# A change to a kernel

A Trainium2 kernel in Tile. Each change is traced through the code before it is run; then its result is given, and at the end why.

## The inputs

From the reference program:

~~~python
D_MODEL = 1024
BATCH = 1
SEQ = 256
DEPTH = 1
N_MIXERS = 4
EPS = 1e-6
CONV_WIDTH = 31
HGRN_EXPAND = 128
HGRN_HEADS = D_MODEL // HGRN_EXPAND
HGRN_CHUNK = 64
POOL_WINDOWS = (2, 4, 8, 16)
POOL_GROUPS = len(POOL_WINDOWS)
POOL_DIM = D_MODEL // POOL_GROUPS
SB_HEADS = 16
SB_HEAD_DIM = D_MODEL // SB_HEADS
SB_BLOCK = 128
MOE_GROUPS = 4
MOE_EXPERTS_PER_GROUP = 8
MOE_EXPERTS = MOE_GROUPS * MOE_EXPERTS_PER_GROUP
MOE_TOP_K = 2
MOE_HIDDEN = D_MODEL // 2
MOE_BLOCK = 128
DEPTH_2 = 2
N_A = DEPTH_2 // 2
N_B = DEPTH_2 - N_A
H_A = 16
NOPE_A = 64
ROPE_A = 32
V_A = 64
Q_LORA = 768
KV_LORA = 256
WIDTH_A = H_A * V_A
QBLOCK = 128
H_B = 16
HD_B = 64
WIDTH_B = H_B * HD_B
MOBA_BLOCK = 256
MOBA_TOPK = 3
QCHUNK = 8
THETA = 10000.0
LN_EPS = 1e-5
RMS_EPS = 1e-6
ALPHA = (2 * DEPTH_2) ** 0.25
BETA = (8 * DEPTH_2) ** (-0.25)
_drawn_inputs = setup_inputs
def setup_inputs(seed=0):
    out = dict(first_inputs(seed))
    for name, value in second_inputs(seed + 1).items():
        if name != "x":
            out[name + "_2"] = value
    return out
def setup_inputs(seed=0):
    import zlib
    import numpy as np
    out = dict(_drawn_inputs(seed))
    spreads = {}
    factors = {'ada_b': 3.007,
     'norm_mix_g': 5.403,
     'conv_b_in': 8.0,
     'conv_b_dw': 7.356,
     'conv_ln_g': 4.909,
     'conv_ln_b': 6.692,
     'moe_b_rg': 8.0,
     'moe_b_re': 8.0,
     'mla_q_norm_2': 8.0,
     'mla_kv_norm_2': 8.0}
    for name, (base, spread) in spreads.items():
        noise = np.random.default_rng([zlib.crc32(name.encode()), seed]).standard_normal(out[name].shape)
        drawn = base * np.exp(spread * noise) if base else spread * noise
        out[name] = __import__('jax').numpy.asarray(drawn.astype(out[name].dtype))
    for name, factor in factors.items():
        out[name] = (out[name] * factor).astype(out[name].dtype)
    return out
~~~

## The kernel

This version passes the check below. Parts that the changes do not touch are left out, as marked.

~~~python
from contextlib import ExitStack
import concourse.bass as bass
import concourse.tile as tile
from concourse import mybir
F32 = mybir.dt.float32
F32R = mybir.dt.float32r
I32 = mybir.dt.int32
AF = mybir.ActivationFunctionType
OP = mybir.AluOpType
AX = mybir.AxisListType
P = 128
T = 256
NT = 2
D = 1024
KD = 8
E = 32
NS = E - 1
FIXED = 4
FH = 512
CAP = 64
TAPS = 31
PADL = 31
UW = PADL + T
VW = 284
EPS = 1e-6
NH = 16
QL = 768
KVL = 256
RD = 32
ALPHA = 4.0 ** 0.25
LN_EPS = 1e-5
BIG = 1.0e30
V_C, V_AB, V_MIX, V_FFN, V_BIN, V_BDW, V_LNG, V_LNB, V_QN, V_KN, V_FIN = 0, 8, 56, 64, 72, 88, 96, 104, 112, 118, 120
V_ROWS = 128
W_LG, W_LB = 0, 8
# ... lines 36 to 38 left out
CONV_PE = (4, 5, 6, 7)
VV_N = (1, 2)
VV_ACT = [(n, b) for n in VV_N for b in range(4)]
WSP = 4
HALVED = (3,)
ADA_AT = (2, 3)
CONV = ((0,), (4,), (1,), (5,), (6,), (2, 3), (7,))
PRE = 1
LAST_CUT = 4
RING_A = 3
RING_B = 3
RING_D_AT = (1, 2)
RING_D = 2
OVF_AT = 20
TC_ACT = (1,3,5,7)
SPLIT_AHEAD = 2
TC_FIRST = 3
TC_TAGS = ("pt", "pt", "sc2", "sc3")
KR_ACT = 1
KN_ACT = (1, 3)
ROT_Q = ("pj","sc3")
ROT_KV = ("pj", "sc0", "sc3", "sc1")
ROT_Q0 = ("pj", "pj")
ROT_OUT = ("pj", "pj", "sc0", "sc1")
ROT_B = ("pj", "pj", "sc0", "sc1")
QC_ACT = (0,1)
SPLIT_FIRST = 2
SPLIT_EARLY = 2
GATE_A = ()
GATE_B = (0, 1)
OUT_A = 4, 1
OUT_B = 4, 2
WARM = 3
SPLIT_WAIT = 2
FIN_ACT = ((0, 1), (1, 0))
CQ_FIRST = 2
def pieces():
    out = []
    def add(shape, *key):
        out.append((key, shape))
    def add_ada(v):
        for h in range(2):
            add((KD, 512), "ada", v * D + h * 512)
# ... lines 82 to 92 left out
    def add_moe(e, part):
        add(((KD, FH), (KD, FH), (4, D))[part], "moe", e, part)
# ... lines 95 to 117 left out
PIECES, WO_AT, MOE_FROM, MOE_TO = pieces()
class Weights:
    def __init__(self, nc, pools, ahead):
        self.nc, self.pools, self.ahead = nc, pools, ahead
        self.src, self.tiles, self.nload, self.nget, self.cap = [], [], 0, 0, 1 << 30
        self.named, self.cuts = {}, {}
    def add(self, ap, shape, pool=None):
        if pool is None:
            pool = self.pools.pop(0)
            self.pools.append(pool)
        self.src.append((ap, shape, pool))
    def fill(self, upto):
        while self.nload < min(upto, self.cap, len(self.src)):
            ap, shape, pool = self.src[self.nload]
            if callable(ap):
                ap = ap()
            n = 1
            for s in shape:
                n *= s
            t = self.named.get(pool, pool).tile([P, 4096], F32, name="w", tag="w")
            v = t[:, :n]
            if len(shape) == 2:
                v = v.rearrange("p (a b) -> p a b", a=shape[0])
            elif len(shape) == 3:
                v = v.rearrange("p (a b c) -> p a b c", a=shape[0], b=shape[1])
            h = n // self.cuts.get(self.nload, 1)
            for i in range(0, n, h):
                self.nc.sync.dma_start(t[:, i:i + h], ap[:, i:i + h])
            self.tiles.append(v)
            self.nload += 1
    def peek(self, n):
        self.fill(self.nget + n + 1)
        return self.tiles[self.nget + n]
    def get(self):
        i = self.nget
        self.fill(i + 1 + self.ahead)
        self.nget += 1
        t = self.tiles[i]
        self.tiles[i] = None
        return t
def build(tc, A, out, dbg=None, stop=None):
# ... lines 159 to 161 left out
    PSUM = bass.MemoryType.PSUM
    def dump(name, t):
        if name in dbg:
            nc.sync.dma_start(dbg[name], t)
    def mm(o, l, r, start, stop):
        ins = nc.tensor.matmul(o, l, r, start=start, stop=stop)
        if pe_order:
            tc.keep_in_program_order(ins)
        return ins
    def tr(o, i):
        ins = nc.tensor.transpose(o, i, ident)
        if pe_order:
            tc.keep_in_program_order(ins)
    pe_order = []
    const = ctx.enter_context(tc.tile_pool(name="const", bufs=1))
    ring_a = ctx.enter_context(tc.tile_pool(name="ring_a", bufs=RING_A))
    ctxR, ctxE = ExitStack(), ExitStack()
    ring_b = ctxR.enter_context(tc.tile_pool(name="ring_b", bufs=RING_B))
# ... lines 180 to 187 left out
    W = Weights(nc, order, 2 * (RING_A + RING_B))
    slot_expert = {}
    def expert_weights(i, n):
        if i not in slot_expert:
            slot_expert.clear()
            slot_expert[i] = nc.values_load(eidx[0:1, i:i + 1], engines=[mybir.EngineType.SP], min_val=i, max_val=i + 1,
                                            skip_runtime_bounds_check_because="an index and a comparison's result")
        return A["moe"][bass.ds(slot_expert[i], 1), n].rearrange("o p n -> p (o n)")
    flat, at = A["wst"], 0
# ... lines 197 to 215 left out
    rt = ctxR.enter_context(tc.tile_pool(name="rt", bufs=1))
    ctxH = ExitStack()
    hx = ctxH.enter_context(tc.tile_pool(name="hx", bufs=1, side="right"))
    pre = ctxB.enter_context(tc.tile_pool(name="pre", bufs=1))
    cst = const.tile([P, C_SEL], F32, name="cst")
    cstp = pre.tile([P, C_N - C_SEL], F32, name="cstp")
    vec = pre.tile([P, V_ROWS], F32, name="vec")
    vecl = const.tile([P, V_ROWS - V_QN], F32, name="vecl")
    x2 = pre.tile([P, NT, D], F32, name="x2")
    vraw = pre.tile([P, P], F32, name="vraw")
# ... lines 226 to 233 left out
    ones = pre.tile([P, P], F32, name="ones")
    nc.vector.memset(ones, 1.0)
    mean1 = pre.tile([P, P], F32, name="mean1")
    nc.vector.memset(mean1, 1.0 / D)
    crep = pre.tile([P, KD, 32], F32, name="crep")
    nident = pre.tile([P, P], F32R, name="nident")
    nc.vector.tensor_scalar(nident, ident, -1.0, None, op0=OP.mult)
    modc = const.tile([P, 48], F32, name="modc")
    zeros = pre.tile([P, 74], F32, name="zeros")
    nc.vector.memset(zeros, 0.0)
    aff = const.tile([P, 2, KD], F32, name="aff")
    small = const.tile([P, 16], F32, name="small")
    expn = const.tile([P, 8], F32, name="expn")
    nc.gpsimd.memset(expn, -0.5)
    def rsqrt(dst, ss, scale, eps):
        n = dst.shape[-1]
        nc.vector.tensor_scalar(dst, ss, scale, eps, op0=OP.mult, op1=OP.add)
        return nc.gpsimd.tensor_tensor(out=dst, in0=dst, in1=expn[:, :n], op=OP.pow)
    def split(hi, lo, src, eng=None):
        a = nc.scalar.copy(hi, src)
        return a, (eng or nc.vector).tensor_sub(lo, src, hi.bitcast(F32))
    def scaled_split(hi, lo, src, g):
        a = nc.scalar.activation(hi, src, AF.Identity, scale=g)
        return a, nc.vector.scalar_tensor_tensor(lo, src, g, hi.bitcast(F32), op0=OP.mult, op1=OP.subtract)
    def ada_steps(pt, w, ks, bias=None):
        for k in ks:
            j = k % 4
            if k >= 4 and bias is not None:
                r = V_AB + bias + j
                mm(pt[32 * j:32 * j + 32, P * j:P * j + P], ident[:, r:r + 1].to_broadcast([P, 32]), vraw, False, False)
            mm(pt[32 * j:32 * j + 32, :], crep[:, k, :], w[:, k, :], k < 4, k >= 4)
    def ada_sums(psp, w, bias=None):
        pt = psp.tile([P, 512], F32, name="adp", tag="adp")
        ada_steps(pt, w, range(KD), bias)
        return pt
    def ada_part(psp, pool, ps=None, bias=None):
        pt = ada_sums(psp, W.get(), bias)
        if ps is None:
            ps = pool.tile([P, 512], F32, name="ads", tag="ads")
        nc.scalar.copy(ps, pt)
        return ps
    def ada_cols(v, psp, pool):
        for h in range(2):
            ps = ada_part(psp, pool)
            pc = psp.tile([P, 4, 4, 32], F32, name="adc", tag="adc")
            for q in range(4):
                nc.tensor.transpose(pc[:, q].rearrange("p j r -> p (j r)"), ps[:, P * q:P * q + P], ident)
            c = slice(8 * v + 4 * h, 8 * v + 4 * h + 4)
            nc.vector.reduce_sum(modc[:, c], pc[:, :, :, 0], axis=AX.X)
            nc.vector.tensor_add(modc[:, c], modc[:, c], vec[:, V_AB + 8 * v + 4 * h:V_AB + 8 * v + 4 * h + 4])
    wk = ctxB.enter_context(tc.tile_pool(name="wk", bufs=2))
    ctxP = ExitStack()
    xy = ctxP.enter_context(tc.tile_pool(name="xy", bufs=1))
    ctxV = ExitStack()
    cv = ctxV.enter_context(tc.tile_pool(name="cv", bufs=1))
    ctxS = ExitStack()
    wsp = ctxS.enter_context(tc.tile_pool(name="wsp", bufs=WSP))
    psA = ctxB.enter_context(tc.tile_pool(name="psA", bufs=1, space=PSUM))
    psU = ctxB.enter_context(tc.tile_pool(name="psU", bufs=2, space=PSUM))
    wr = pre.tile([P, KD, 36], F32, name="wr")
    br = pre.tile([P, 36], F32, name="br")
    wdw = pre.tile([P, KD, TAPS], F32, name="wdw")
    pv = psU.tile([P, P], F32, name="pv", tag="tp")
# ... lines 297 to 307 left out
    sq = xy.tile([P, D], F32, name="sq", tag="up")
    st = pre.tile([P, 8], F32, name="st")
# ... lines 310 to 312 left out
    xn = xy.tile([P, NT, D], F32, name="xn", tag="y")
    for t in range(NT):
        nc.vector.tensor_scalar(xn[:, t, :], x2[:, t, :], st[:, 2 + t:3 + t], None, op0=OP.mult)
    def transpose_k(src, k):
        pt = psU.tile([P, T], F32, name="pt", tag="tp")
        for t in range(NT):
            nc.tensor.transpose(pt[:, P * t:P * t + P], src[:, t, P * k:P * k + P], ident)
        return pt
    ada_cols(1, psA, wk)
    xT = xy.tile([P, KD, T], F32, name="xT", tag="up")
# ... lines 323 to 328 left out
    def halves(w, c0):
        ws = []
        for i in range(2):
            wh = wsp.tile([P, 4, P], F32R, name="wh", tag="wh")
            wl = wsp.tile([P, 4, P], F32R, name="wl", tag="wl")
            split(wh, wl, w[:, 4 * i:4 * i + 4, c0:c0 + P])
            ws.append((wh, wl))
        return ws
    first = halves(W.peek(2), 0)
    ada_cols(0, psA, wk)
    hh = hx.tile([P, KD, T], F32R, name="hh")
    hl = hx.tile([P, KD, T], F32R, name="hl")
# ... lines 341 to 345 left out
    y = xy.tile([P, KD, T], F32, name="y", tag="y")
    def uproj(w, c0, ws=None):
        ws = ws or halves(w, c0)
        pu = psU.tile([P, T], F32, name="pu", tag="pu")
        n = 0
        for k in range(KD):
            wh, wl = ws[k // 4]
            for l, r in ((wh, hh), (wh, hl), (wl, hh)):
                mm(pu, l[:, k % 4, :], r[:, k, :], n == 0, n == 23)
                n += 1
        return pu
    def conv_taps(ms):
        for k in range(TAPS):
            for m in ms:
                u = up[:, m, k + 1:k + 1 + T]
                if k == 0:
                    nc.vector.tensor_scalar(y[:, m, :], u, wdw[:, m, 0:1], vec[:, V_BDW + m:V_BDW + m + 1],
                                            op0=OP.mult, op1=OP.add)
                else:
                    nc.vector.scalar_tensor_tensor(y[:, m, :], u, wdw[:, m, k:k + 1], y[:, m, :],
                                                   op0=OP.mult, op1=OP.add)
    def conv_pe(m, n):
        py = psU.tile([P, T], F32, name="py", tag="pu")
        cvp = (cv, cv2)[n % 2]
        vs = []
        wb = cvp.tile([P, 4, 8, 32], F32, name="wb")
        nc.scalar.dma_start(wb.rearrange("p b g c -> p (b g c)"), A["wbd"][n])
        for b in range(4):
            vv = cvp.tile([P, VW], F32, name="vv", tag=f"vv{b}")
# ... lines 375 to 377 left out
            else:
                pvv = psU.tile([P, VW], F32, name="pvv", tag="tp")
# ... lines 380 to 388 left out
    for q in range(4):
        w = W.get()
        for i in range(2):
# ... lines 392 to 394 left out
            if up is None:
                up = xy.tile([P, KD, UW], F32, name="up", tag="up")
                nc.gpsimd.memset(up[:, :, 0:PADL], 0.0)
            sg = wk.tile([P, T], F32, name="sg", tag="sg")
# ... lines 399 to 405 left out
    cv2 = ctxV.enter_context(tc.tile_pool(name="cv2", bufs=1))
    ring_c = ctxE.enter_context(tc.tile_pool(name="ring_c", bufs=1, side="right"))
# ... lines 408 to 410 left out
    mp = wk.tile([P, T], F32, name="mp", tag="mp", bufs=1)
    CONV_ORDER = [k for g in CONV for k in g]
    asum = wk.tile([P, T], F32, name="asum", tag="asum", bufs=1)
    def running_sum(i, acc, new, first):
        if i == first + 1:
            nc.gpsimd.tensor_add(acc, y[:, CONV_ORDER[first], :], new)
        elif i > first:
            nc.gpsimd.tensor_add(acc, acc, new)
    def products(col, src, stop):
        for t in range(NT):
            mm(pst[:, col + t:col + t + 1], src[:, P * t:P * t + P], mean1[:, 0:1], False, stop and t == NT - 1)
    def chunk_stats(i, k):
        sub = nc.vector.tensor_sub(y[:, k, :], y[:, k, :], mp)
        s2 = wk.tile([P, T], F32, name="s2", tag="sg" if i < 6 else "ads")
# ... lines 425 to 439 left out
    g2b = rt.tile([P, D], F32, name="g2b")
    def ada_at(i):
# ... lines 442 to 445 left out
        if i == ADA_AT[1]:
            ada_cols(3, psA, wk)
            sw = pre.tile([P, KD, 36], F32, name="sw")
            s36 = pre.tile([P, 36], F32, name="s36")
            nc.vector.tensor_tensor(out=sw, in0=wr, in1=modc[:, 24:32].unsqueeze(2).to_broadcast([P, KD, 36]), op=OP.mult)
            nc.vector.reduce_sum(s36, sw.rearrange("p k n -> p n k"), axis=AX.X)
            pc36 = psA.tile([P, 36], F32, name="pc36", tag="adc")
# ... lines 453 to 456 left out
    for group in CONV:
# ... lines 458 to 461 left out
        for k in group:
            if i == PRE - 1:
                pmp = psA.tile([P, T], F32, name="pmp", tag="pmu")
# ... lines 465 to 467 left out
                pms = psA.tile([P, T], F32, name="pms", tag="pmu")
                pst = psA.tile([P, 4], F32, name="pst", tag="adr")
# ... lines 470 to 472 left out
            elif i >= PRE:
                if i == KD - 1:
                    pe_order.append(1)
                chunk_stats(i, k)
            ada_at(i)
# ... lines 478 to 481 left out
    wsp = ctxP.enter_context(tc.tile_pool(name="wsp", bufs=WSP))
    xt = ctxP.enter_context(tc.tile_pool(name="xt", bufs=1))
    g1b = xt.tile([P, D], F32, name="g1b")
    nc.scalar.dma_start(g1b, A["vecs"][V_AB + 16:V_AB + 24, :].rearrange("r c -> (r c)").unsqueeze(0).to_broadcast([P, D]))
    def rows_of(w, k, in_order=False):
        wh = wsp.tile([P, 512], F32R, name="wh", tag="wh")
        wl = wsp.tile([P, 512], F32R, name="wl", tag="wl")
        for a in split(wh, wl, w[:, k, :]):
            if in_order:
                keep(a)
        return wh, wl
    keep = tc.keep_in_program_order
    wo = W.peek(wo_at - W.nget)
    wos = [rows_of(wo, k, True) for k in range(2)]
    def centre(*ks):
        for k in ks:
            keep(nc.vector.tensor_sub(y[:, k, :], y[:, k, :], pms))
    ga = [W.get(), W.get()]
    pga = [psA.tile([P, 512], F32, name="adp", tag=tag) for tag in ("adp", "adc")]
    gate1 = [wk.tile([P, 512], F32, name="ads", tag="ads") for h in range(2)]
    ada_steps(pga[0], ga[0], range(0, 6))
    keep(nc.vector.tensor_copy(st[:, 0:4], pst))
    keep(nc.vector.tensor_mul(st[:, 2:4], st[:, 2:4], st[:, 2:4]))
    keep(nc.vector.scalar_tensor_tensor(st[:, 0:2], st[:, 0:2], EPS, st[:, 2:4], op0=OP.add, op1=OP.subtract))
    nc.gpsimd.tensor_tensor(out=st[:, 0:2], in0=st[:, 0:2], in1=expn[:, 0:2], op=OP.pow)
    keep(nc.scalar.activation(small[:, 8:9], small[:, 0:1], AF.Silu))
    centre(0, 1)
    wos.append(rows_of(wo, 2, True))
    rst = wk.tile([P, T], F32, name="rst", tag="mp", bufs=1)
    for t in range(NT):
        keep(nc.vector.tensor_scalar(rst[:, P * t:P * t + P], ident, st[:, t:t + 1], None, op0=OP.mult))
    prs = psA.tile([P, T], F32, name="prs", tag="adr")
    mm(prs, ones, rst, True, True)
    ada_steps(pga[0], ga[0], range(6, 8))
    ada_steps(pga[1], ga[1], range(KD))
    wos.append(rows_of(wo, 3, True))
    del wo
    yh = xy.tile([P, KD, T], F32R, name="yh", tag="up")
    yl = xt.tile([P, KD, T], F32R, name="yl")
    yss = []
    for k in range(KD + 1):
        if k < KD:
            keep(nc.vector.tensor_mul(y[:, k, :], y[:, k, :], prs))
            yss.append(wk.tile([P, T], F32, name="ysl", tag="ht"))
            keep(nc.scalar.activation(yss[k], y[:, k, :], AF.Silu, scale=vec[:, V_LNG + k:V_LNG + k + 1],
                                      bias=vec[:, V_LNB + k:V_LNB + k + 1]))
            keep(nc.scalar.copy(yh[:, k, :], yss[k]))
            if k < 2:
                keep(nc.scalar.copy(gate1[k], pga[k]))
        if k:
            keep(nc.vector.tensor_sub(yl[:, k - 1, :], yss[k - 1], yh[:, k - 1, :].bitcast(F32)))
        if k + 2 < KD:
            centre(k + 2)
    del yss, ga, pga
    x2T = y
    pl = psA.tile([P, 72], F32, name="pl", tag="pmu")
    mm(pl, ones, zeros[:, 0:72], True, False)
    ss = pre.tile([P, 2, NT], F32, name="ss")
    def wout(po, t, k, wh, wl):
        c = slice(P * t, P * t + P)
        mm(po, yh[:, k, c], wh, k == 0, False)
        mm(po, yl[:, k, c], wh, False, False)
        mm(po, yh[:, k, c], wl, False, k == KD - 1)
    def residual(h, t, po, cut):
        n = 512 // cut
        for i in range(cut):
            c = slice(512 * h + n * i, 512 * h + n * i + n)
            r = wk.tile([P, n], F32, name="rg", tag="ads")
            nc.vector.tensor_mul(r, po[:, n * i:n * i + n], g1b[:, c])
            nc.vector.tensor_add(x2[:, t, c], x2[:, t, c], r)
        r = wk.tile([P, 512], F32, name="rq", tag="rq", bufs=1)
        nc.scalar.activation(r, x2[:, t, 512 * h:512 * h + 512], AF.Square, accum_out=ss[:, h, t:t + 1])
    pts = {}
    def turn(k, ts=(0, 1)):
        if k not in pts:
            pts[k] = psU.tile([P, T], F32, name="pt", tag="tp")
        for t in ts:
            tr(pts[k][:, P * t:P * t + P], x2[:, t, P * k:P * k + P])
        if ts[-1] == NT - 1:
            (nc.vector.tensor_copy if k % 2 else nc.scalar.copy)(x2T[:, k, :], pts.pop(k))
    def router(k):
        for t in range(NT):
            mm(pl[:, 36 * t:36 * t + 36], x2T[:, k, P * t:P * t + P], wr[:, k, :], False, k == KD - 1 and t == NT - 1)
    po = [psU.tile([P, 512], F32, name="po", tag="pu") for t in range(NT)]
    w = W.get()
    for k in range(KD):
        ws = wos[k] if k < WSP else rows_of(w, k)
        for t in range(NT):
            wout(po[t], t, k, *ws)
        if k in (3, 5):
            h = k // 2 - 1
            c = slice(512 * h, 512 * h + 512)
            pr = psA.tile([P, 512], F32, name="adw", tag="adc")
            mm(pr, sel, gate1.pop(0), True, True)
            nc.vector.tensor_add(g1b[:, c], pr, g1b[:, c])
            del pr
        if k == 4:
            ada_part(psA, wk, g2b[:, 0:512], 40)
    del wos, ws
    ada_part(psA, wk, g2b[:, 512:], 44)
    for t in range(NT):
        residual(0, t, po[t], 1)
    w = W.get()
    po = [psA.tile([P, 512], F32, name="po", tag="adr"), psU.tile([P, 512], F32, name="po", tag="pu")]
    for k in range(KD - 2):
        ws = rows_of(w, k)
        for t in range(NT):
            wout(po[t], t, k, *ws)
        del ws
        for i in range(2):
            if k >= KD - 4:
                router(2 * (k - KD + 4) + i)
        for i in range(2):
            if KD - 5 <= k < KD - 3:
                turn(2 * (k - KD + 5) + i)
    ws = [rows_of(w, k) for k in (KD - 2, KD - 1)]
    del w
    for t in range(NT):
        for i in range(2):
            wout(po[t], t, KD - 2 + i, *ws[i])
        residual(1, t, po[t], 1 + t)
    del ws, po
    def gate2(h):
        pr = psA.tile([P, 512], F32, name="adr", tag="adc")
        mm(pr, sel, g2b[:, 512 * h:512 * h + 512], True, True)
        return pr
    pr = gate2(0)
    nc.scalar.copy(g2b[:, 0:512], pr)
    for t in range(NT):
        for k in (4, 5):
# ... lines 612 to 617 left out
    dump("x2", x2)
    del yh, yl, y, x2T
    ctxP.close()
    xs = ctxE.enter_context(tc.tile_pool(name="xs", bufs=1, side="right"))
    ring_d = ctxE.enter_context(tc.tile_pool(name="ring_d", bufs=RING_D, side="right"))
# ... lines 623 to 626 left out
    rsqrt(st[:, 6:8], st[:, 4:6], 1.0 / D, EPS)
    nc.scalar.activation(expn[:, 4:5], st[:, 6:7], AF.Exp, scale=0.0)
    rs2 = rt.tile([P, NT], F32, name="rs2")
    nc.vector.tensor_copy(rs2, st[:, 6:8])
    xh2 = xs.tile([P, NT, D], F32R, name="xh2")
    xl2 = xs.tile([P, NT, D], F32R, name="xl2")
    dr = wk.tile([P, NT, P], F32, name="dr", tag="mp", bufs=1)
# ... lines 634 to 638 left out
    for t in range(NT):
        for j in range(2):
            pws.append(psA.tile([P, 512], F32, name="pw", tag=("adr", "adp")[j]) if t else
                       psU.tile([P, 512], F32, name="pw", tag="pu"))
# ... lines 643 to 645 left out
    def rest_of_rows(t):
        for j in range(2):
            keep(nc.scalar.copy(xl2[:, t, 512 * j:512 * j + 512], pws[2 * t + j]))
    lg = pre.tile([P, NT, 36], F32, name="lg")
# ... lines 650 to 652 left out
    posp = rt.tile([P, NT, E], F32, name="posp")
    turns = rt.tile([P, 2, E], F32, name="turns")
    eidx = rt.tile([1, E], I32, name="eidx")
    G = rt.tile([P, NT, E], F32, name="G")
    r1 = rt.tile([P, NT, 16], F32, name="r1")
# ... lines 658 to 660 left out
    g4 = rt.tile(B4, F32, name="g4")
    eq4 = pre.tile(B4, F32, name="eq4")
    em = pre.tile(B32, F32, name="em")
    t32 = rt.tile(B32, F32, name="t32")
    oh1 = rt.tile(B32, F32, name="oh1")
    oh2 = rt.tile(B32, F32, name="oh2")
    def first_max(val, n, mx, oh, tmp):
        b = [P, NT, n]
        nc.vector.reduce_max(mx, val, axis=AX.X)
        nc.vector.tensor_tensor(out=tmp, in0=val, in1=mx.to_broadcast(b), op=OP.is_lt)
        nc.vector.scalar_tensor_tensor(tmp, tmp, 64.0, i32[:, 0:n].unsqueeze(1).to_broadcast(b),
                                       op0=OP.mult, op1=OP.add)
        nc.vector.tensor_reduce(out=r1[:, :, 15:16], in_=tmp, op=OP.min, axis=AX.X)
        nc.vector.tensor_tensor(out=oh, in0=tmp, in1=r1[:, :, 15:16].to_broadcast(b), op=OP.is_equal)
# ... lines 675 to 683 left out
    first_max(em, E, m2, oh2, t32)
    keep(nc.vector.tensor_add(em, oh1, oh2))
    nc.vector.tensor_tensor(out=r1[:, :, 4:5], in0=m2, in1=m1, op=OP.subtract)
    keep(nc.scalar.activation(g4, g4, AF.Exp))
    keep(nc.scalar.copy(g2b[:, 512:], pr))
    rest_of_rows(0)
    keep(nc.scalar.activation(r1[:, :, 4:5], r1[:, :, 4:5], AF.Exp))
    rest_of_rows(1)
    pp = psA.tile([P, NT + 1, E], F32, name="pp", tag="adc")
    mm(pp[:, 0, :], tri, em[:, 0, :], True, True)
    mm(pp[:, 1, :], ones, em[:, 0, :], True, False)
    mm(pp[:, 1, :], tri, em[:, 1, :], False, True)
    mm(pp[:, 2, :], ones, em[:, 0, :], True, False)
    mm(pp[:, 2, :], ones, em[:, 1, :], False, True)
    keep(nc.vector.scalar_tensor_tensor(posp, pp[:, 0:NT, :], 1.0, em, op0=OP.add, op1=OP.mult))
    late, gone = turns[:, 0, :], turns[:, 1, :]
    keep(nc.vector.tensor_scalar(late, pp[:, 2, :], 0.5, 64.0, op0=OP.is_gt, op1=OP.mult))
    del pr, pws, pp
    ctxB.close()
    ring_f = ctxE.enter_context(tc.tile_pool(name="ring_f", bufs=1, side="right"))
    W.named["f"] = ring_f
    W.cap = moe_from + 3 * OVF_AT + 2 + RING_A + RING_B + 1 + RING_D + 1
    def take_turns():
        low, number = r1[:, 0, 14:15], slot64[:, 0:E]
        nc.vector.tensor_add(late, late, number)
        nc.vector.tensor_reduce(out=low, in_=late[:, FIXED:], op=OP.min, axis=AX.X)
        nc.vector.tensor_scalar(low, low, float(E), None, op0=OP.min)
        nc.vector.tensor_scalar(late, number, low, None, op0=OP.is_ge)
        nc.vector.tensor_scalar(gone, number, low, None, op0=OP.is_equal)
        nc.vector.scalar_tensor_tensor(eidx[:, 0:NS], late[0:1, 0:NS], -1.0, number[0:1, 0:NS], op0=OP.add, op1=OP.add)
        nc.vector.tensor_scalar(eidx[:, NS:], low[0:1, :], -1.0, None, op0=OP.add)
    def gates():
        nc.vector.reduce_sum(r1[:, :, 3:4], g4, axis=AX.X)
        nc.vector.scalar_tensor_tensor(r1[:, :, 5:6], r1[:, :, 4:5], 1.0, r1[:, :, 3:4], op0=OP.add, op1=OP.mult)
        nc.vector.reciprocal(r1[:, :, 5:6], r1[:, :, 5:6])
        nc.vector.tensor_mul(r1[:, :, 6:7], r1[:, :, 5:6], r1[:, :, 4:5])
        nc.vector.tensor_tensor(out=G, in0=oh1, in1=r1[:, :, 5:6].to_broadcast(B32), op=OP.mult)
        nc.vector.tensor_tensor(out=t32, in0=oh2, in1=r1[:, :, 6:7].to_broadcast(B32), op=OP.mult)
        nc.vector.tensor_add(G, G, t32)
    ctxC = ExitStack()
    mo = ctxC.enter_context(tc.tile_pool(name="mo", bufs=1))
    pacc = ctxC.enter_context(tc.tile_pool(name="pacc", bufs=1, space=PSUM))
    pme = ctxC.enter_context(tc.tile_pool(name="pme", bufs=2, space=PSUM))
    acc = [[pacc.tile([P, 512], F32, name=f"acc{t}{j}") for j in range(2)] for t in range(NT)]
    def one_hots(n, pcol, slots, tag="oh", first=False):
        oh = mo.tile([P, NT, n, CAP], F32R, name="oh", tag=tag)
        for t in range(NT):
            for i in range(n):
                ins = nc.vector.tensor_scalar(oh[:, t, i], slots, pcol(i, t), None, op0=OP.is_equal)
                if first:
                    keep(ins)
        return oh
    def gather(oh, xg, ks, w, pg=None):
        if pg is None:
            pg = pme.tile([P, 512], F32, name="pg", tag="x")
        for i, k in enumerate(ks):
            n = 0
            for t in range(NT):
                for x in (xh2, xl2):
                    mm(pg[:, w * i:w * i + w], x[:, t, P * k:P * k + P], oh[:, t].rearrange("p e s -> p (e s)"),
                       n == 0, n == 3)
                    n += 1
        for i, k in enumerate(ks):
            pk = pg[:, w * i:w * i + w]
            if k % 2:
                nc.vector.tensor_scalar(xg[:, k, :w], pk, aff[:, 1, k:k + 1], modc[:, 24 + k:25 + k],
                                        op0=OP.mult, op1=OP.add)
            else:
                nc.scalar.activation(xg[:, k, :w], pk, AF.Identity, scale=aff[:, 1, k:k + 1],
                                     bias=modc[:, 24 + k:25 + k])
    def scatter_matrix(oh, e):
        pt = pme.tile([P, NT, P + 2 * E], F32, name="pt2", tag="x")
        for t in range(NT):
            mm(pt[:, t, :], oh[:, t, e % 4:e % 4 + 2].rearrange("p e s -> p (e s)"), ig[:, 2 * E * t:2 * E * t + P + 2 * E],
               True, True)
        pt = pt.rearrange("p t q -> p (t q)")
        se = mo.tile([P, 2, T], F32R, name="se")
        gs = mo.tile([P, 2], F32, name="gs", tag="gs", bufs=2)
        c = slice(2 * E, 2 * E + T)
        nc.scalar.copy(se[:, 0, :], pt[:, c])
        for i in range(2):
            nc.scalar.copy(se[64 * i:64 * i + 64, 1, :], pt[64 - 64 * i:128 - 64 * i, c])
        nc.vector.tensor_reduce(out=gs, in_=pt.rearrange("p (b h e) -> p e b h", b=6, h=2)[:, e:e + 2, 0:6:5, :],
                                op=OP.add, axis=AX.XY)
# ... lines 768 to 770 left out
    def last_scatter_matrix(oh, e):
        pt = pme.tile([P, NT, P + 2 * E], F32, name="pt2", tag="pgu")
        for t in range(NT):
            mm(pt[0:64, t, :], oh[:, t, e % 4], ig[:, 2 * E * t:2 * E * t + P + 2 * E], True, True)
        pt = pt.rearrange("p t q -> p (t q)")
        se = mo.tile([P, T], F32R, name="se1", tag="hid")
        gs = mo.tile([P, 2], F32, name="gs", tag="gs", bufs=2)
        for i in range(2):
            nc.scalar.copy(se[64 * i:64 * i + 64, :], pt[0:64, 2 * E:2 * E + T])
        nc.vector.tensor_reduce(out=gs[0:64, 0:1], in_=pt[0:64].rearrange("p (b h e) -> p e b h", b=6, h=2)[:, e:e + 1, 0:6:5, :],
                                op=OP.add, axis=AX.XY)
        nc.vector.tensor_copy(gs[64:128, 0:1], gs[0:64, 0:1])
        return se, gs
    def gated_scatter_matrix(pc, gc, slots):
        pt = pme.tile([P, T], F32, name="pt3", tag="x")
        for t in range(NT):
            go = mo.tile([P, 2, CAP], F32, name="go", tag="hid")
            for i in range(2):
                nc.vector.tensor_scalar(go[:, i], slots, pc[:, t:t + 1], gc[:, t:t + 1], op0=OP.is_equal, op1=OP.mult)
            tr(pt[:, P * t:P * t + P], go.rearrange("p e s -> p (e s)"))
            del go
        se = mo.tile([P, T], F32, name="sef", tag="se")
        nc.scalar.copy(se, pt)
        return se
    def proj_in(pgu, i, xs, w, k0=0, n=KD):
        for k in range(k0, k0 + n):
            for j in range(2):
                mm(pgu[64 * j:64 * j + 64, 256 * i:256 * i + 256], xs(k), w[:, k - k0, 256 * j:256 * j + 256],
                   k == 0, k == KD - 1)
    def hidden(pgu):
        hid = mo.tile([P, 256], F32, name="hid", tag="hid")
        nc.scalar.activation(hid, pgu[:, 0:256], AF.Silu)
        nc.vector.tensor_mul(hid, pgu[:, 256:512], hid)
        return hid
    def hidden_t(hid):
        pt = pme.tile([P, 256], F32, name="pth", tag="x")
        for q in range(2):
            tr(pt[:, P * q:P * q + P], hid[:, P * q:P * q + P])
        hT = mo.tile([P, 2, 2, CAP], F32, name="hTe", tag="hTe")
        nc.vector.tensor_copy(hT, pt.rearrange("p (q j s) -> p q j s", q=2, j=2))
        return hT
    def proj_out(hT, swap, w, between=None, tag="x"):
        pys = pme.tile([P, 512], F32, name="pys", tag=tag)
        for c in range(4):
            j, q = c // 2, c % 2
            if c == 2 and between is not None:
                between()
            for i in range(2):
                o = 512 * (i ^ swap)
                mm(pys[64 * i:64 * i + 64, :], hT[:, q, j, :], w(c, o), c == 0, c == 3)
        return pys
    def overflow():
        with tc.For_i(0, E, 1) as e:
            ex = nc.values_load(eidx[0:1, bass.ds(e, 1)], engines=[mybir.EngineType.Pool], min_val=0, max_val=E - 1,
                                skip_runtime_bounds_check_because="an index of an expert")
            pc = mo.tile([P, NT], F32, name="pc", tag="pc")
            gc = mo.tile([P, NT], F32, name="gc", tag="gc")
# ... lines 828 to 830 left out
            def part(n, k, c=0):
                wt = mo.tile([P, 512], F32, name="wo", tag="yh1")
                q = (D * k + c) if n == 2 else 512 * k
                nc.gpsimd.dma_start(wt, A["moe"][bass.ds(ex, 1), n, :, q:q + 512].rearrange("o p n -> p (o n)"))
                return wt
            so = mo.tile([P, CAP], F32, name="so", tag="so")
            xg = mo.tile([P, KD, CAP], F32, name="xgo", tag="yl0")
            for r in range(1, T // CAP + 1):
# ... lines 839 to 842 left out
                pgu = pme.tile([P, 512], F32, name="pgu", tag="x")
# ... lines 844 to 849 left out
                ys = mo.tile([P, 512], F32, name="yse", tag="yh0")
                for j in range(2):
                    nc.vector.tensor_mul(ys[64 * j:64 * j + 64, :], pys[64 * j:64 * j + 64, :],
                                         g2b[64 * j:64 * j + 64, 512 * j:512 * j + 512])
                del pys, hid
                for t in range(NT):
                    for j in range(2):
                        mm(acc[t][j], se[64 * j:64 * j + 64, P * t:P * t + P], ys[64 * j:64 * j + 64, :], False, False)
                del se, ys
    def scatter(item, t, first, last, js=(1, 0)):
        for j in js:
            for q in range(2):
                ins = mm(acc[t][j], item[0][:, j, P * t:P * t + P], item[1][j][q], first and q == 0, last and q == 1)
        return ins
    def start(e, xg, i, pgu, w, half=None):
        k0, n = (0, KD) if half is None else (KD // 2 * half, KD // 2)
        proj_in(pgu, i, lambda k: xg[:, k, CAP * (e % 4):CAP * (e % 4) + CAP], w[:, k0:k0 + n], k0, n)
    def group(e):
        return (one_hots(4, lambda i, t: posp[:, t, e + i:e + i + 1], slot64, first=e == 0),
                mo.tile([P, KD, 4 * CAP], F32, name="xg", tag="xg"))
    def most_slots(mxi):
        mx = mo.tile([P, 2], F32, name="mx")
        nc.vector.reduce_max(mx[:, 0:1], posp.rearrange("p t e -> p (t e)"), axis=AX.X)
        pm = pme.tile([1, P], F32, name="pm", tag="x")
        nc.tensor.transpose(pm, mx[:, 0:1], ident)
        nc.vector.reduce_max(mx[0:1, 1:2], pm, axis=AX.X)
        nc.vector.tensor_copy(mxi, mx[0:1, 1:2])
    mxi = rt.tile([1, 1], I32, name="mxi")
    nxt = group(0)
    take_turns()
    W.fill(W.nget + W.ahead)
    gates()
    for q in range(4):
        gather(*nxt, range(2 * q, 2 * q + 2), 4 * CAP, acc[q // 2][q % 2])
    drop = mo.tile([P, NT, 2], F32, name="drop")
    for c in (posp, G):
        d = mo.tile([P, NT, E], F32, name="d", tag="so")
# ... lines 887 to 898 left out
    ig = mo.tile([P, P + 4 * E], F32R, name="ig")
    nc.scalar.copy(ig[:, 2 * E:2 * E + P], ident)
    for t in range(NT):
        c = (P + 2 * E) * t
        nc.scalar.copy(ig[:, c:c + E], G[:, t, :])
        nc.vector.tensor_sub(ig[:, c + E:c + 2 * E], G[:, t, :], ig[:, c:c + E].bitcast(F32))
    oh, xg = nxt
    nxt = done = hid = hn = None
    def ahead():
        nonlocal hn
        hn = hidden_t(hid)
    def put():
        for t in range(NT):
            scatter(done, t, e < 4, False)
    for e in range(NS):
        if e == OVF_AT:
            put()
        if e == OVF_AT:
            W.cap = 1 << 30
            rv = nc.values_load(mxi[0:1, 0:1], min_val=0, max_val=T + CAP)
            with tc.If(rv > CAP):
                overflow()
            rd = mo.tile([P, NT], F32, name="rd")
            nc.vector.reciprocal(rd, rs2)
            dg = mo.tile([P, 2, NT, P], F32R, name="dg", tag="yt")
# ... lines 924 to 930 left out
        if e == 0:
            pgu = pme.tile([P, 512], F32, name="pgu", tag="pgu")
# ... lines 933 to 938 left out
        if e + 1 < NS:
            pgu = pme.tile([P, 512], F32, name="pgu", tag="pgu")
# ... lines 941 to 946 left out
        if e % 2 == 0:
# ... lines 948 to 961 left out
            if e + 1 < NS:
                y = [[mo.tile([P, 512], F32R, name=f"y{q}{j}", tag=f"y{q}{j}") for q in "hl"] for j in range(2)]
            else:
                yz = mo.tile([P, 2, 512], F32R, name="yz", tag="xg")
# ... lines 966 to 977 left out
        yt = mo.tile([P, 512], F32, name="yt", tag="yt")
# ... lines 979 to 990 left out
    xq = ctxD.enter_context(tc.tile_pool(name="xq", bufs=1, side="right"))
    x2 = xq.tile([P, NT, D], F32, name="x3")
    sp = ctxD.enter_context(tc.tile_pool(name="sp", bufs=4, side="right"))
    class Splits:
        def __init__(self):
            self.plan, self.ready, self.held, self.n = [], [], {}, 0
            self.after = ()
        def add(self, piece, view, shape):
            self.plan.append((piece, view, shape))
        def make(self):
# ... lines 1001 to 1013 left out
            h = sp.tile([P, 1024], F32R, name="sh", tag="sh")[:, :m].rearrange(pat, **kw)
            l = sp.tile([P, 1024], F32R, name="sl", tag="sl")[:, :m].rearrange(pat, **kw)
# ... lines 1016 to 1020 left out
        def get(self):
            while self.n < len(self.plan) and len(self.ready) <= SPLIT_AHEAD:
                self.make()
            return self.ready.pop(0)
    S = Splits()
    def plan_chunks(piece, cs, k=KD):
        for c in cs:
            S.add(piece, lambda w, c=c: w[:, :, P * c:P * c + P], (k, P))
    def plan_rows(piece, n):
        for k0 in range(0, KD, 2):
            S.add(piece, lambda w, k0=k0: w[:, k0:k0 + 2, :], (2, n))
    def plan_kv(c, s_):
        S.add("ukv", lambda w: w.rearrange("p k (h s d) -> p k h s d", s=2, d=64)[:, :, 8 * c:8 * c + 8, s_, :],
              (2, 8, 64))
    def plan_q(i):
        for c in (2, 0, 1):
            S.add(f"uq{i}", lambda w, c=c: (w.rearrange("p k (h d) -> p k h d", d=96)[:, :, :, 64:96] if c == 2 else
                                            w.rearrange("p k (h d) -> p k h d", d=96)[:, :, 2 * c:2 * c + 2, 0:64]),
                  (6, 4, 32) if c == 2 else (6, 2, 64))
# ... lines 1040 to 1071 left out
    pw = pme.tile([P, 512], F32, name="pw", tag="pgu")
# ... lines 1073 to 1076 left out
    junk = mo.tile([P, KD, 4 * CAP], F32, name="junk", tag="xg").rearrange("p a b -> p (a b)")
    sts = const.tile([P, 16], F32, name="sts")
    bm = mo.tile([P, NT, 8], F32, name="bm", tag="so")
# ... lines 1080 to 1095 left out
    S.after = (a, v)[:SPLIT_WAIT]
# ... lines 1097 to 1102 left out
        S.ready, S.held = [], {}
# ... lines 1104 to 1106 left out
    tl = ctxD.enter_context(tc.tile_pool(name="tl", bufs=1))
    t8 = ctxD.enter_context(tc.tile_pool(name="t8", bufs=7))
    tw = ctxD.enter_context(tc.tile_pool(name="tw", bufs=2))
    ps = ctxD.enter_context(tc.tile_pool(name="ps", bufs=1, space=PSUM))
    tbl = tl.tile([P, T_N], F32, name="tbl")
    nc.scalar.dma_start(tbl, A["tbl"])
    one1 = tl.tile([P, 1], F32, name="one1")
    nc.vector.memset(one1, 1.0)
    v2 = tl.tile([P, 32], F32, name="v2")
    v2r = tl.tile([32, P], F32, name="v2r")
    nc.scalar.dma_start(v2r, A["vecs2"])
    def tab(a, n=T):
        return tbl[:, a:a + n]
    def rows(*aps):
        t = big("rows", shape=(2, D))
        for i, ap in enumerate(aps):
            nc.scalar.dma_start(t[:, i, :], ap.to_broadcast([P, D]))
        return t
    def big(name, dt=F32, shape=(KD, T)):
        return t8.tile([P, *shape], dt, name=name, tag="t8")
    def to_channels(ts, src, g_col, b_col, hi, lo):
        c = slice(P * ts[0], P * ts[-1] + P)
        n = P * len(ts)
        for k in range(KD):
            tag = TC_TAGS[k % len(TC_TAGS)]
            pt = ps.tile([P, n], F32, name="pt", tag=tag, bufs=2 if tag == "pt" else 1)
# ... lines 1133 to 1138 left out
            xf = tw.tile([P, n], F32, name="xf", tag="xf")
# ... lines 1140 to 1148 left out
    def accumulator(n):
        tag = rotation.pop(0)
        rotation.append(tag)
        return ps.tile([P, n], F32, name="pj", tag=tag, bufs=2 if tag == "pj" else 1)
    def proj_t(wh, wl, kk, xh, xl):
        po = accumulator(T)
        for k in range(kk):
            mm(po, wh(k), xh[:, k, :], k == 0, False)
            mm(po, wh(k), xl[:, k, :], False, False)
            mm_last[:] = mm(po, wl(k), xh[:, k, :], False, k == kk - 1),
        return po
    mm_last = []
    def chunk_t(kk, xh, xl, pat=None):
        wh, wl = S.get()
        if pat is not None:
            wh, wl = wh.rearrange(pat), wl.rearrange(pat)
        return proj_t(lambda k: wh[:, k], lambda k: wl[:, k], kk, xh, xl)
    def proj_tok(n, xh, xl, held=2, cut=1):
        pieces = [(0, accumulator(n), slice(0, n))]
        for i in range(cut):
            pieces.append((1, accumulator(n // cut), slice(n // cut * i, n // cut * (i + 1))))
        def part(t, po, cols, k0, wh, wl):
            c = slice(P * t, P * t + P)
            for k in range(2):
                q = k0 + k
                mm(po, xh[:, q, c], wh[:, k, cols], q == 0, False)
                mm(po, xl[:, q, c], wh[:, k, cols], False, False)
                mm(po, xh[:, q, c], wl[:, k, cols], False, q == KD - 1)
# ... lines 1177 to 1181 left out
        ws = [S.get() for i in range(held)]
# ... lines 1183 to 1187 left out
    def rope_end():
        dst, raw, rh, rl, rot, cos, sin = ropes.pop(0)
        pr = ps.tile([P, T], F32, name="pr", tag="pt", bufs=2)
# ... lines 1191 to 1196 left out
        t1 = tw.tile([P, T], F32, name="t1", tag="xf")
# ... lines 1198 to 1203 left out
    def rope_flush():
        while ropes:
            rope_end()
    spare = [0, 1, 2]
    def rope_t(dst, pin, rot, cos, sin):
        raw = tw.tile([P, T], F32, name="raw", tag="raw")
        nc.scalar.copy(raw, pin)
        rh = rl = last = None
        if rot.dtype == F32R:
            spare.append(spare.pop(0))
            rh, rl = (cqh[:, 2 * spare[0] + i] for i in range(2))
            last = split(rh, rl, raw)[1]
        ropes.append((dst, raw, rh, rl, rot, cos, sin))
        if len(ropes) > 1:
            rope_end()
        return last
    mask = tab(T_MASK)
    def scores(q, k):
        sc = [ps.tile([P, 384], F32, name=f"sc{h}", tag=f"sc{h}") for h in range(4)]
        for t in range(NT):
            n = P * (t + 1)
            o = P * t
            for h in range(4):
                mm(sc[h][:, o:o + n], q(h)[:, P * t:P * t + P], k(h)[:, 0:n], True, True)
        return sc
    def softmax(t, sc, scale, nscale):
        n = P * (t + 1)
        o = P * t
        sm = tw.tile([P, 4, n], F32, name="sm", tag=f"sm{t}")
        st = tw.tile([P, 16], F32, name="st", tag="st", bufs=4)
# ... lines 1234 to 1241 left out
        return sm, st
    def exps(t, sm, st, scale):
        for h in range(4):
            nc.scalar.activation(sm[:, h, :], sm[:, h, :], AF.Exp, bias=st[:, 4 + h:5 + h],
                                 scale=scale if isinstance(scale, float) else scale[:, t:t + 1],
                                 accum_out=st[:, 8 + h:9 + h])
        nc.vector.reciprocal(st[:, 12:16], st[:, 8:12])
    def attend(i, probs, v, sgate, ogh, ogl):
        pts = [tw.tile([P, 384], F32, name="pT", tag="pT", bufs=4) for j in range(4)]
        for t in range(NT):
# ... lines 1252 to 1254 left out
            for kc in range(t + 1):
                pt = ps.tile([P, 4, P], F32, name="ptp", tag="pt", bufs=2)
# ... lines 1257 to 1264 left out
        for c in range(2):
            po = ps.tile([P, T], F32, name="po", tag="pt", bufs=2)
# ... lines 1267 to 1273 left out
            og = tw.tile([P, T], F32, name="og", tag="xf")
            nc.vector.tensor_mul(og, po, sgate[:, c, :])
            split(ogh[:, cc, :], ogl[:, cc, :], og)
    def mixer(xh, xl, queries, keys, v, scale, nscale, ogh, ogl, gate_first):
# ... lines 1278 to 1280 left out
        for i in range(4):
# ... lines 1282 to 1284 left out
            sg = tw.tile([P, 2, T], F32, name="sg", tag="sg")
# ... lines 1286 to 1300 left out
    def out_norm(xtok, ogh, ogl, write, held, cut):
        z = big("z", shape=(NT, D))
        bs = tw.tile([P, NT, 2 * cut, 6], F32, name="bs", tag="bs")
        mv = tw.tile([P, NT, 2], F32, name="mv", tag="mv")
        rs = tw.tile([P, NT, 2], F32, name="rs", tag="rs")
# ... lines 1306 to 1342 left out
    cqh = tl.tile([P, 6, T], F32R, name="cqh")
    cql = tl.tile([P, 6, T], F32R, name="cql")
    sqq = big("sqq", shape=(6, T))
    def latent_q(i):
        pq = chunk_t(KD, xh, xl)
        a, v = scaled_split(cqh[:, i, :], cql[:, i, :], pq, vecl[:, i:i + 1])
        nc.scalar.activation(sqq[:, i, :], pq, AF.Square)
        if 0 < i < 5:
            nc.gpsimd.tensor_add(sqq[:, 0, :], sqq[:, 0, :], sqq[:, i, :])
        return v
    for i in range(CQ_FIRST):
        latent_q(i)
    ckh = tl.tile([P, 2, T], F32R, name="ckh")
    ckl = tl.tile([P, 2, T], F32R, name="ckl")
    for k in range(2):
        pt = ps.tile([P, T], F32, name="ptc", tag="pt", bufs=2)
# ... lines 1359 to 1362 left out
    kr4 = tl.tile([P, NT, 3, RD], F32, name="kr4")
    nc.vector.tensor_copy(kr4, kr3.unsqueeze(2).to_broadcast([P, NT, 3, RD]))
    ptk = ps.tile([P, T], F32, name="ptk", tag="sc2")
# ... lines 1366 to 1394 left out
    with tc.issue_after(pn_last.ins):
        pst = ps.tile([P, 8], F32, name="pst", tag="pt", bufs=2)
# ... lines 1397 to 1399 left out
        rq = tl.tile([P, 2 * NT], F32, name="rq")
# ... lines 1401 to 1406 left out
        wh, wl = (z.rearrange("p k h d -> p k (h d)") for z in S.get())
# ... lines 1408 to 1416 left out
    pv2 = ps.tile([P, 32], F32, name="pv2", tag="pt", bufs=2)
# ... lines 1418 to 1420 left out
    def mla_q(i):
        qc = tw.tile([P, 4, T], F32, name="qc", tag="qn")
# ... lines 1423 to 1438 left out
    def write4(t, z, mu, rs):
        r, nmr = rs[:, 0:1], rs[:, 1:2]
        nc.vector.scalar_tensor_tensor(nmr, mu, -1.0, r, op0=OP.mult, op1=OP.mult)
        for q in range(4):
            c = slice(256 * q, 256 * q + 256)
            if q % 2:
                a = nc.scalar.activation(x4n[:, t, c], z[:, c], AF.Identity, scale=r, bias=nmr)
            else:
                v = nc.vector.tensor_scalar(x4n[:, t, c], z[:, c], mu, r, op0=OP.subtract, op1=OP.mult)
        return a, v
# ... lines 1449 to 1454 left out
    def x4_part(m, after):
        with tc.issue_after(after.ins):
            t, c = m // 4, slice(512 * (m // 2 % 2), 512 * (m // 2 % 2) + 512)
            if m % 2:
                nc.vector.tensor_add(x4[:, t, c], x4[:, t, c], gb[:, 1, c])
            else:
                nc.vector.tensor_mul(x4[:, t, c], x4n[:, t, c], gb[:, 0, c])
# ... lines 1462 to 1465 left out
    def values(h):
        pvv = proj_tok(512, xh, xl)
        for t in range(NT):
            nc.scalar.mul(v[:, t, 512 * h:512 * h + 512], pvv[t][0], 0.5)
# ... lines 1470 to 1477 left out
    def moba_q(i):
        qn = tw.tile([P, 2, T], F32, name="qn", tag="qn")
        for c in range(2):
            rope_t([qn[:, c, :]], chunk_t(KD, xh, xl), r64, tab(T_COSB), tab(T_SINB))
        return lambda h: qn[64 * (h % 2):64 * (h % 2) + 64, h // 2, :]
# ... lines 1483 to 1504 left out
def host(inputs):
# ... lines 1506 to 1538 left out
    for dim, cc, ss, rr in ((RD, T_COSA, T_SINA, T_R32), (64, T_COSB, T_SINB, T_R64)):
# ... lines 1540 to 1543 left out
        tb[:, cc:cc + T] = np.tile(cos.T, (P // dim, 1))
        tb[:, ss:ss + T] = np.tile(sin.T, (P // dim, 1))
# ... lines 1546 to 1574 left out
def kernel(**inputs):
# ... lines 1576 to 1580 left out
    aps = {n: nc.dram_tensor("in_" + n, v.shape, mybir.dt.from_np(v.dtype), kind="ExternalInput").ap()
           for n, v in arrays.items()}
    out = nc.dram_tensor("out", (T, D), F32, kind="ExternalOutput").ap()
# ... lines 1584 to 1588 left out
~~~

## The check

Each version is built for the chip and then run in the instruction-level simulator with its race detector on. The run must end, and the outputs must be finite and agree with the reference within bounds. A version can fail by a data race, a semaphore race, a deadlock, NaN or inf, wrong values, a read of memory that it has not written, or a refusal by the build. The simulator fills memory that was never written with NaN and refuses most reads of bytes that still belong to an earlier tile. Tile gives a tile its slot at its first write; tiles of one tag take their slots in the order in which the code first writes them, while other ready work may be reordered; a deadlock over slots is found when the kernel is built. The race detector takes semaphore waits and drains, with what follows from them, as order. Queue order serves between TensorE's matmuls and transposes, except in the row-tile case below; on another engine it does not order a compute instruction's write after an earlier compute instruction's read, whatever the distance. It also counts as data races, when nothing orders them, two engines on one PSUM bank and 32-partition quadrant, reads included; two matmuls from different row tiles of one tiling mode into one bank and quadrant; and two Pool instructions in which different Q7 cores both read or both write the same 16 partitions, the cores being counted from each operand's start partition. A wait on an engine's compute instruction covers its earlier compute instructions. Most reads of SBUF or PSUM bytes last written under another tensor's name are refused, padding included.

## Change 1, to the kernel above

~~~diff
--- before.py
+++ after.py
@@ -518,21 +518,6 @@
     del wo
     yh = xy.tile([P, KD, T], F32R, name="yh", tag="up")
     yl = xt.tile([P, KD, T], F32R, name="yl")
-    yss = []
-    for k in range(KD + 1):
-        if k < KD:
-            keep(nc.vector.tensor_mul(y[:, k, :], y[:, k, :], prs))
-            yss.append(wk.tile([P, T], F32, name="ysl", tag="ht"))
-            keep(nc.scalar.activation(yss[k], y[:, k, :], AF.Silu, scale=vec[:, V_LNG + k:V_LNG + k + 1],
-                                      bias=vec[:, V_LNB + k:V_LNB + k + 1]))
-            keep(nc.scalar.copy(yh[:, k, :], yss[k]))
-            if k < 2:
-                keep(nc.scalar.copy(gate1[k], pga[k]))
-        if k:
-            keep(nc.vector.tensor_sub(yl[:, k - 1, :], yss[k - 1], yh[:, k - 1, :].bitcast(F32)))
-        if k + 2 < KD:
-            centre(k + 2)
-    del yss, ga, pga
     x2T = y
     pl = psA.tile([P, 72], F32, name="pl", tag="pmu")
     mm(pl, ones, zeros[:, 0:72], True, False)
@@ -564,10 +549,29 @@
             mm(pl[:, 36 * t:36 * t + 36], x2T[:, k, P * t:P * t + P], wr[:, k, :], False, k == KD - 1 and t == NT - 1)
     po = [psU.tile([P, 512], F32, name="po", tag="pu") for t in range(NT)]
     w = W.get()
-    for k in range(KD):
-        ws = wos[k] if k < WSP else rows_of(w, k)
-        for t in range(NT):
-            wout(po[t], t, k, *ws)
+    ys = [None] * KD
+    for k in range(-1, KD):
+        n = k + 1
+        if n < KD:
+            keep(nc.vector.tensor_mul(y[:, n, :], y[:, n, :], prs))
+            ys[n] = wk.tile([P, T], F32, name="ysl", tag="ht")
+            keep(nc.scalar.activation(ys[n], y[:, n, :], AF.Silu, scale=vec[:, V_LNG + n:V_LNG + n + 1],
+                                      bias=vec[:, V_LNB + n:V_LNB + n + 1]))
+            keep(nc.scalar.copy(yh[:, n, :], ys[n]))
+            if n < 2:
+                keep(nc.scalar.copy(gate1[n], pga[n]))
+        if n:
+            keep(nc.vector.tensor_sub(yl[:, k, :], ys[k], yh[:, k, :].bitcast(F32)))
+            ys[k] = None
+        if n + 2 < KD:
+            centre(n + 2)
+        if WSP <= n < KD:
+            wos.append(rows_of(w, n, True))
+        if not n:
+            continue
+        for t in range(NT):
+            wout(po[t], t, k, *wos[k])
+        wos[k] = None
         if k in (3, 5):
             h = k // 2 - 1
             c = slice(512 * h, 512 * h + 512)
@@ -577,7 +581,7 @@
             del pr
         if k == 4:
             ada_part(psA, wk, g2b[:, 0:512], 40)
-    del wos, ws
+    del wos, ga, pga
     ada_part(psA, wk, g2b[:, 512:], 44)
     for t in range(NT):
         residual(0, t, po[t], 1)
@@ -725,6 +729,7 @@
     pacc = ctxC.enter_context(tc.tile_pool(name="pacc", bufs=1, space=PSUM))
     pme = ctxC.enter_context(tc.tile_pool(name="pme", bufs=2, space=PSUM))
     acc = [[pacc.tile([P, 512], F32, name=f"acc{t}{j}") for j in range(2)] for t in range(NT)]
+    oh_last = []
     def one_hots(n, pcol, slots, tag="oh", first=False):
         oh = mo.tile([P, NT, n, CAP], F32R, name="oh", tag=tag)
         for t in range(NT):
@@ -732,6 +737,7 @@
                 ins = nc.vector.tensor_scalar(oh[:, t, i], slots, pcol(i, t), None, op0=OP.is_equal)
                 if first:
                     keep(ins)
+                    oh_last.append(ins)
         return oh
     def gather(oh, xg, ks, w, pg=None):
         if pg is None:
@@ -876,9 +882,10 @@
         nc.vector.tensor_copy(mxi, mx[0:1, 1:2])
     mxi = rt.tile([1, 1], I32, name="mxi")
     nxt = group(0)
-    take_turns()
+    with tc.issue_after(oh_last[-1].ins):
+        take_turns()
+        gates()
     W.fill(W.nget + W.ahead)
-    gates()
     for q in range(4):
         gather(*nxt, range(2 * q, 2 * q + 2), 4 * CAP, acc[q // 2][q % 2])
     drop = mo.tile([P, NT, 2], F32, name="drop")
~~~

### Trace

1. The hunks in the diff's order.
 - Hunk 1 removes the `yss` loop that stood before `pl`. It held tag "ht", the reads of `prs` and `pga`, the writes of `yh`/`yl`, and `centre(2)` to `centre(7)`, which read `pms`.
 - Hunk 2 puts that work into the first output-projection loop, k = -1 to 7 with n = k + 1. `rows_of(w, n, True)` for n = 4 to 7 is now made one trip ahead, with both splits kept in order (tags "wh"/"wl", pool `wsp`, WSP = 4).
 - Hunk 3 moves the deletion of `ga` and `pga` behind the loop.
 - Hunks 4 and 5 collect the one-hot instructions in `oh_last`.
 - Hunk 6 puts `take_turns()` and `gates()` under `tc.issue_after(oh_last[-1].ins)` and moves `W.fill` behind both.

2. Index trace of the new loop.
 - k=-1, n=0: y0 is multiplied by `prs`, `ys[0]` is made, yh0 is copied, `gate1[0]` is copied, `centre(2)` runs, and `continue` is taken.
 - k=0, n=1: the same for chunk 1, then yl0 from `ys[0]` and yh0, `centre(3)`, and wout with `wos[0]`.
 - k=3, n=4: y4, yl3, `centre(6)`, rows 4, wout 3.
 - k=7, n=8: yl7, then wout 7.
 
 Every y chunk is centred before its multiplication: 0 and 1 earlier by `centre(0, 1)`, 2 to 7 two trips ahead. Every yl chunk is written before the wout that reads it. The values in this order are right.

3. Tag "ht" in `wk` has two slots. `ys[n]` takes the slot of `ys[n-2]`, whose last read is the yl subtraction of trip n-1, which comes earlier in the code. No later read of an old tile remains, so this tag cannot block.

4. Does keeping `pga` alive longer block tag "adc"? The first `adw` tile is written at k=3. `pga[1]` is last read by `gate1[1]`'s copy at n=1. A release depends on a tile's accessors. The removed code held eight `yss` tiles in a two-slot tag while passing, so a live Python name does not hold a slot. Nothing blocks here.

5. Tag "pmu" in `psA`, bufs=1. Its tenants are `pmp`, then `pms = psA.tile([P, T], F32, name="pms", tag="pmu")`, then `pl = psA.tile([P, 72], F32, name="pl", tag="pmu")`. The first write of `pl` is `mm(pl, ones, zeros[:, 0:72], True, False)`, and it still stands before the loop. `centre` reads `pms`: `nc.vector.tensor_sub(y[:, k, :], y[:, k, :], pms)`. Before the change all eight centre reads preceded that matmul in the code. Now only `centre(0, 1)` does; `centre(2)` to `centre(7)` are traced after it, in trips n=0 to n=5. Since `pms`'s release depends on all its accessors, the matmul into `pl` has to wait for `centre(7)`.

6. Is that delay merely harmless, with the matmul into `pl` sinking below `centre(7)`? `pe_order.append(1)` ran at i == KD - 1 in the convolution loop. From then on `mm` does `tc.keep_in_program_order(ins)`. So on TensorE the matmul into `pl` comes before every `wout` matmul, wout of k=0 included. No printed line empties `pe_order`; a few lines there are left out. TensorE therefore cannot begin wout 0 until `centre(7)` is done.

7. Can VectorE reach `centre(7)` without any wout? Its kept order in the new loop is:
 - n=0: y0, centre 2
 - n=1: y1, yl0, centre 3
 - n=2: y2, yl1, centre 4
 - n=3: y3, yl2, centre 5
 - n=4: y4, yl3, centre 6, then the `tensor_sub` of wl row 4
 - n=5: y5, yl4, centre 7, then wl row 5
 
 The wl subtraction of row 4 is kept, because the call is `rows_of(w, n, True)` and `keep(a)` runs for both results of `split`. It stands before `centre(7)` in the code; what holds `centre(7)` back, through y5's kept multiplication, is the `tensor_add` into `g1b` of k=3, traced between the two: it reads `pr`, whose matmul is kept behind wout 3.

8. What does wl row 4 need? `wsp` has WSP = 4 buffers, and rows 0 to 3 of `wos` fill all four "wh" and all four "wl" slots before the loop. Row 4's wh and wl take the slots of row 0. Row 0 is read by wout 0: `mm(po, yh[:, k, c], wh, ...)`, `mm(po, yl[:, k, c], wh, ...)` and `mm(po, yh[:, k, c], wl, ...)`. Row 0's release thus waits for wout 0 on TensorE. The kept ScalarE copy of wh row 4 waits for the same release, and wl row 4 also reads that wh.

9. Closing the chain: `pl`'s first matmul waits for `pms` to be released, hence for `centre(7)`. `centre(7)` stands behind the `tensor_add` into `g1b` of k=3 on VectorE. That add waits for `pr`'s matmul, which is kept behind wout 3 and so behind wout 0; wl row 4 waits for row 0's slot, hence for wout 0 too. Wout 0 stands behind `pl`'s matmul on TensorE. That is a cycle of one slot wait, two kept orders and the add's read of `pr`; row 4's slot wait only stands beside it. The old code lacked it: `centre(7)` was traced before the `pl` matmul.

10. Could other tenants loosen the cycle? The `po` tiles sit in psU's "pu" with two slots, separate from "pmu". `prs` holds "adr" until y7 is multiplied, and the next "adr" tile printed is the second-half `po`, written after the loop. Neither frees `pms` or row 0 earlier. Is there a way out in which `pl` gets the slot while `pms` is still read? Tile's dependency tracking rules that out, since the release has all accessors as predecessors.

11. The last hunk, briefly. `oh_last` is filled because `group(0)` calls `one_hots` with `first=e == 0`, giving eight instructions, the last on VectorE. `issue_after` adds edges only on that engine, to instructions traced later. `take_turns` still precedes `W.fill`, so `eidx` is written before any load that indexes by it. `gates` writes G, which is read later by the `drop` loop and `ig`. None of these waits points backward.

12. Weighing: values, tag "ht", "adc" and the expert-side hunk hold. The cycle over "pmu" and the two kept orders follows from the printed orders and does not depend on timing. A slot deadlock is found when the kernel is built, ahead of any data check. The forecast is a deadlock; the remaining doubt is how strictly `keep_in_program_order` binds and the few lines left out around `pe_order`.

Verdict before the run: it deadlocks (chance of passing: 6 in 100).

### Result

The version deadlocked.

~~~text
DeadlockException: Deadlock detected!
Tile pl_1450 (needed by I-1451, InstMatmult from kernel.py::167) is waiting for a slot of tag 'pmu' of pool 'psA' (bufs=1); all of that tag's slots are held by pms_910.
Tile wh_1504 (needed by I-1506, InstTensorCopy from kernel.py::253) is waiting for a slot of tag 'wh' (without tag= or offset=, a tile's tag is its name) of pool 'wsp' (bufs=4); all of that tag's slots are held by wh_1398, wh_1402, wh_1425, wh_1444.
Tile w_1044 (needed by I-1045, InstDMACopy from kernel.py::145) is waiting for a slot of tag 'w' (without tag= or offset=, a tile's tag is its name) of pool 'ring_a' (bufs=3); all of that tag's slots are held by w_252, w_311, w_871.
Tile w_1127 (needed by I-1128, InstDMACopy from kernel.py::145) is waiting for a slot of tag 'w' (without tag= or offset=, a tile's tag is its name) of pool 'ring_b' (bufs=3); all of that tag's slots are held by w_1024, w_272, w_869.
Tile w_1406 (needed by I-1407, InstDMACopy from kernel.py::145) is waiting for a slot of tag 'w' (without tag= or offset=, a tile's tag is its name) of pool 'ring_c' (bufs=1); all of that tag's slots are held by w_867.
If the tiles on a line above must be live at the same time, raise bufs= for their tag or give some of them another tag.
  line 1591, in kernel: with tile.TileContext(nc) as tc:
~~~

## Trying a fix

Step 9 found a cycle through `pl_1450`, which waits for `pms_910`; beside it row 4's `wh_1504` waits behind rows 0 to 3, `wh_1398` to `wh_1444`. Moving the `pl` tile and its opening matmul behind the new loop keeps the interleaving and the kept splits.

~~~diff
--- before.py
+++ after.py
@@ -520,6 +520,4 @@
     yl = xt.tile([P, KD, T], F32R, name="yl")
     x2T = y
-    pl = psA.tile([P, 72], F32, name="pl", tag="pmu")
-    mm(pl, ones, zeros[:, 0:72], True, False)
     ss = pre.tile([P, 2, NT], F32, name="ss")
     def wout(po, t, k, wh, wl):
@@ -582,4 +580,6 @@
         if k == 4:
             ada_part(psA, wk, g2b[:, 0:512], 40)
+    pl = psA.tile([P, 72], F32, name="pl", tag="pmu")
+    mm(pl, ones, zeros[:, 0:72], True, False)
     del wos, ga, pga
     ada_part(psA, wk, g2b[:, 512:], 44)
~~~

Every `centre` now precedes the opening write of `pl` in the code, so no first-loop `wout` stands behind the slot of `pms`. `router` first runs in the second projection loop, after that matmul has opened its group. Tile count and space are unchanged. The remaining risk is a second fault hidden by the deadlock, in the kept row splits, the later `adw` tiles or the `issue_after` block; the printed orders show no backward wait there. Chance of passing: 86 in 100.

The patched version passed the check.

The run confirms that moving the `pl` tile and its opening matmul cures the fault for the check; the patched version was not run on a chip. The interleaved loop and the kept row splits remain. What is given up is the early place of one matmul on TensorE: it now follows all first-loop `wout` matmuls. By the printed orders it could also stand in trip n=5, right after `centre(7)`, but that place was not run. The expert-side hunks were not tested alone.

## Why change 1 failed

A tile in a one-slot tag can be written only after every access of the tile before it, and an engine kept in program order holds back all kept work behind that write. The first part is the slot rule of step 5, and the message shows `pms_910` still holding the only slot of 'pmu'; the second comes from `mm` and `keep` in the code. Before the change, all reads of `pms` stood ahead of the `pl` matmul in the code, and none of them waited for a `wout`.

On a chip. The build stops while the instructions are being ordered, so no program exists and nothing reaches a chip.

The trace in hindsight. The forecast was right. Steps 5 to 9 decided it, and they hold: `centre(7)` falls in n=5, and the `tensor_add` into `g1b` and wout 3 in n=4. Step 6 rested partly on left-out lines around `pe_order`; the deadlock, and the pass once the `pl` matmul moved, fit its reading. The patched version leaves the names `pms`, `ga` and `pga` as the change had them and passes, in agreement with step 4: a live Python name does not hold a slot here.

To carry over. When reads of a tile move later in the code, find the tile that takes over its slot (in a one-slot tag, the next one). Check whether that tile's first write still stands before those reads in the code, and whether work those reads wait for, directly or through a kept order, must come after that write.
